# A change to a kernel

A Trainium2 kernel in raw Bass. Each change is traced through the code before it is run; then its result is given, and at the end why.

## The inputs

From the reference program:

~~~python
D_MODEL = 1024
BATCH = 1
SEQ = 128
DEPTH = 1
DEC_BATCH = 1
DEC_SEQ = 512
PAST_LEN = 128
GRID_W = 64
EPS = 1e-6
POOL_WIDTH = 256
POOL_GROUPS = 4
POOL_WINDOWS = (2, 4, 8, 16)
HYENA_WIDTH = 256
HYENA_BANDS = 16
HYENA_EMB = 1 + 2 * HYENA_BANDS
HYENA_FFN = 64
SCONV_WIDTH = 256
NA_HEADS = 8
NA_HEAD_DIM = 64
NA_WIDTH = NA_HEADS * NA_HEAD_DIM
NA_ROWS = 8
NA_COLS = 16
QBLK_COLS = 16
KBLK_COLS = 32
CTX_QBLK = 128
N_BRANCH = 4
IN_WIDTH = POOL_WIDTH + 3 * HYENA_WIDTH + 3 * SCONV_WIDTH + 3 * NA_WIDTH
MOE_GROUPS = 4
MOE_EXPERTS_PER_GROUP = 8
MOE_TOP_K = 2
MOE_D_FF = 256
kernel_name = 'hybrid_dit_step'
~~~

The reference program's inputs, by name, type and shape:

~~~text
x_prompt: float32 [1, 128, 1024]
x_sample: float32 [1, 512, 1024]
cache_k: float32 [1, 1, 128, 8, 64]
cache_v: float32 [1, 1, 128, 8, 64]
c: float32 [1, 1024]
c_ctx: float32 [1024]
w_ada: float32 [1, 1024, 6144]
b_ada: float32 [1, 6144]
norm_mix: float32 [1, 1024]
w_in: float32 [1, 1024, 3328]
w_gate: float32 [1, 1024, 4096]
b_gate: float32 [1, 4096]
pool_w: float32 [1, 4, 64, 64]
pool_scale: float32 [1, 256]
hyena_conv: float32 [1, 3, 768]
hyena_f1: float32 [1, 33, 64]
hyena_fb1: float32 [1, 64]
hyena_f2: float32 [1, 64, 64]
hyena_fb2: float32 [1, 64]
hyena_f3: float32 [1, 64, 256]
hyena_freq: float32 [1, 64]
hyena_decay: float32 [1, 256]
hyena_bias: float32 [1, 256]
sconv_w: float32 [1, 3, 256]
na_rpb: float32 [1, 8, 15, 31]
w_br_a: float32 [1, 256, 1024]
w_br_b: float32 [1, 256, 1024]
w_br_c: float32 [1, 256, 1024]
w_br_d: float32 [1, 512, 1024]
w_out: float32 [1, 1024, 1024]
norm_ffn: float32 [1, 1024]
w_route_group: float32 [1, 1024, 4]
b_route_group: float32 [1, 4]
w_route_exp: float32 [1, 4, 1024, 8]
b_route_exp: float32 [1, 4, 8]
w_e_gate: float32 [1, 4, 8, 1024, 256]
w_e_up: float32 [1, 4, 8, 1024, 256]
w_e_down: float32 [1, 4, 8, 256, 1024]
norm_final: float32 [1024]
~~~

## The kernel

This version passes the check below. Parts that the changes do not touch are left out, as marked.

~~~python
from contextlib import ExitStack
import numpy as np
import concourse.bass as bass
from concourse import mybir
F32 = mybir.dt.float32
U32 = mybir.dt.uint32
I32 = mybir.dt.int32
ALU = mybir.AluOpType
ACT = mybir.ActivationFunctionType
AX = mybir.AxisListType
P = 128
D = 1024
KD = D // P
TC, TL = 128, 512
T = TC + TL
NT = T // P
GRID_W = 64
HEADS, HD = 8, 64
NG, NE, FF = 4, 8, 256
EXPERTS = NG * NE
EPS = 1e-6
SCALE = HD ** -0.5
NEG = -1e30
PAD = 8
CPAD = PAD
LPAD = PAD + TC + PAD
WPAD = LPAD + TL + PAD
NBL, NBC = 3 * TL // 4, 3 * TC // 4
RPB_R, RPB_C = 15, 31
BROWS = 14
RPB_PAD = 64
CAP = 112
BLOCKS = -(-T // CAP)
NPAIR = 2 * T
NOV = 16
W0 = 384
CW_ = 256
CHUNKS = [256, 512, 768, 1024, 1280, 1536, 0, 1792, 2048, 2304, 2560, 2816, 3072]
V_CHUNKS = (11, 12)
CHUNK_OF = {at // P + i: c for c, at in enumerate(CHUNKS) if c < 11 for i in range(2)}
SLOT = {t: n % 8 for n, t in enumerate([2, 3, 4, 5, 6, 7, 8, 9, 10, 11, 12, 13, 0, 1])}
BRANCHES = [(0, 0, 2), (2, 2, 2), (1, 1, 2), (3, 3, 4)]
def layout(items):
    at, out = 0, {}
    for name, n in items:
        out[name] = (at, at + n)
        at += n
    out["_"] = (0, at)
    return out
CB = layout([("ident", P), ("ones", P), ("before", P), ("window", GRID_W), ("negdist", NT), ("gid", NG),
             ("eid", NE), ("slot0", EXPERTS), ("pair", 2 * NT), ("invwin", 2), ("edge", 2 * 4 * PAD),
             ("eps", 1), ("thr", BLOCKS - 1), ("blk", 2 * (BLOCKS - 1)), ("iota", NOV), ("nopair", 1)])
CV = layout([("b_ada", 48), ("norm_mix", 8), ("b_gate", 32), ("norm_ffn", 8), ("pool_scale", 2),
             ("hyena_bias", 2), ("hyena_conv", 18), ("sconv_w", 6)])
CW = layout([("c", 16), ("fb1", 1), ("fb2", 1), ("freq", 1)])
def constants():
    f = np.float32
    blob = np.zeros((P, CB["_"][1]), f)
    def put(name, v):
        blob[:v.shape[0], CB[name][0]:CB[name][1]] = v
    i = np.arange(P)
    put("ident", np.eye(P))
    put("ones", np.ones((P, P)))
    put("before", i[:, None] < i[None, :])
    qc, kc = i[:, None] % GRID_W, np.arange(GRID_W)[None, :]
    ws = np.clip(qc - 8, 0, GRID_W - 16)
    put("window", np.where((kc >= ws) & (kc < ws + 16), 0.0, NEG))
    dist = np.concatenate([np.abs(np.arange(TC) - TC // 2) / (TC / 2), np.abs(np.arange(TL) - TL // 2) / (TL / 2)])
    put("negdist", -dist.reshape(NT, P).T)
    put("gid", np.tile(np.arange(NG) - 64.0, (P, 1)))
    put("eid", np.tile(np.arange(NE) - 64.0, (P, 1)))
    put("slot0", np.tile(np.arange(EXPERTS) * float(T), (P, 1)))
    put("pair", np.stack([s * T + t * P + i for s in range(2) for t in range(NT)], 1))
    win = np.array([[2, 8], [4, 16]])[i // 64]
    put("invwin", 1.0 / win)
    edge = np.ones((P, 2, 4, PAD))
    for s, L in enumerate((TC, TL)):
        for side in range(2):
            t = np.arange(PAD) + side * (L - PAD)
            w = win[:, :, None]
            cnt = np.clip(t - w // 2 + w, 0, L) - np.clip(t - w // 2, 0, L)
            edge[:, :, 2 * s + side] = w / cnt
    put("edge", edge.reshape(P, -1))
    put("eps", np.full((P, 1), EPS))
    put("thr", np.tile(CAP * (np.arange(BLOCKS - 1) + 1.0), (P, 1)))
    e, b = i[:32, None], np.arange(BLOCKS - 1)[None, :] + 1
    put("blk", np.stack([e + 0 * b, e * T + b * CAP], 2).reshape(32, -1))
    put("iota", np.tile(np.arange(NOV), (P, 1)))
    put("nopair", np.full((P, 1), 2.0 * NPAIR))
    def odd_dft(L):
        n = 3 * L // 2
        a = 2 * np.pi * ((2 * np.arange(n // 2)[None, :] + 1) * np.arange(n)[:, None] % (2 * n)) / (2 * n)
        fwd = np.concatenate([np.cos(a[:L]), -np.sin(a[:L])], 1)
        b = a[L // 2:L // 2 + L].T * 1.0
        inv = np.concatenate([np.cos(b), -np.sin(b)], 0) * (2.0 / n)
        return fwd.astype(f), inv.astype(f)
# ... lines 97 to 103 left out
    def embed(L):
        t = np.arange(L, dtype=f)
        w = f(2.0 * np.pi / L) * t
        bands = np.linspace(1e-4, 15, 16, dtype=f)
        a = (w[:, None] * bands).astype(f)
        return np.concatenate([(t / f(L - 1))[:, None], np.cos(a), -np.sin(a)], 1).T
# ... lines 110 to 151 left out
STEPS = make_steps()
AT = {s: n for n, s in enumerate(STEPS)}
# ... lines 154 to 169 left out
RING, HELD = 4, 2
SLOTF = 2048
LAST = {}
# ... lines 173 to 175 left out
LOADS = list(LAST.items())
# ... lines 177 to 183 left out
def job(m):
    n = m // 2
    return 2 * (n // NT) + m % 2, n % NT
def build(nc, I, O):
    with ExitStack() as ctx:
        def sb(name, n, parts=P, dt=F32):
            return ctx.enter_context(nc.sbuf_tensor(name, [parts, n], dt))
        def sem(name):
            return ctx.enter_context(nc.semaphore(name))
# ... lines 193 to 197 left out
        scT = sb("scT", 16)
        small = sb("small", 64)
        ssq, rms, rstd = small[:, 10:15], small[:, 15:20], small[:, 20:25]
        negmax, expsum, rowmax, rsum = small[:, 25:27], small[:, 27:29], small[:, 29:31], small[:, 31:33]
        nrm = small[:, 33:37]
        a1 = small[:, 38:54].rearrange("p (k m) -> p k m", k=2)
        RA = sb("hT_region", KD * T)
        RR = sb("ring_region", (RING + HELD) * SLOTF)
        RY = sb("mixer_region", 6 * T)
        RQ = sb("qkv_region", 12 * T)
        RP = sb("padded_region", 8 * WPAD)
        RD = sb("dft_region", 8 * NBL + 2 * NBC + 6 * TL + 2 * TC)
        RB = sb("bias_region", 2 * BROWS * GRID_W)
        RH = sb("hyena_region", 8800)
        def c_(name, parts=P):
            return cb[0:parts, CB[name][0]:CB[name][1]]
        def v_(name):
            return colv[:, CV[name][0]:CV[name][1]]
        ident = c_("ident")
        hT = RA[:, :].rearrange("p (k t) -> p k t", k=KD)
        ring = [RR[:, SLOTF * s:SLOTF * (s + 1)] for s in range(RING + HELD)]
# ... lines 219 to 237 left out
        def ada_row(c):
            return adr[0 if c < 4 else 1 if c < 10 else 2][c % 2]
        FLt = RD[:, 0:fl_n].rearrange("p (k f) -> p k f", k=4)
        FC = RD[:, fl_n:fl_n + 2 * NBC]
        il = fl_n + 2 * NBC
        IL = RD[:, il:il + 6 * TL].rearrange("p (k t) -> p k t", k=6)
        IC = RD[:, il + 6 * TL:il + 6 * TL + 2 * TC].rearrange("p (k t) -> p k t", k=2)
        merged = RD[:, 0:KD * T].rearrange("p (k t) -> p k t", k=KD)
        UF = RH[:, 0:2560].rearrange("p (t c) -> p t c", t=NT)
# ... lines 247 to 270 left out
        pwb = ctx.enter_context(nc.sbuf_tensor("pool_w_blocks", [P, 2, P], F32))
        wA = small[:, 0:5]
        wB = small[:, 5:10]
        wroute = RP[:, 0:KD * 36].rearrange("p (k n) -> p k n", k=KD)
        rbias = RP[:, 288:324]
        lg = RP[:, 324:504].rearrange("p (t n) -> p t n", t=NT)
        b0 = 504
        def take(n):
            nonlocal b0
            b0 += n
            return RP[:, b0 - n:b0]
# ... lines 282 to 295 left out
        idxrow = take(P)
        idx = RB[:, 0:EXPERTS + 1]
        idxo = RB[:, 64:66]
        fin_n = RH[:, 2 * D:3 * D]
        pair_ps = [ctx.enter_context(nc.psum_tensor(f"pair{i}", [P, 1024], F32)) for i in range(4)]
        rows_d = nc.dram_tensor("mod_rows", [64, P], F32, kind="Internal").ap()
        hid_d = nc.dram_tensor("h2_pairs", [NPAIR, D], F32, kind="Internal").ap()
        out_d = nc.dram_tensor("moe_pairs", [NPAIR, D], F32, kind="Internal").ap()
        rpb_d = nc.dram_tensor("rpb_by_column", [HEADS * RPB_R, GRID_W, GRID_W], F32, kind="Internal").ap()
        list_d = nc.dram_tensor("slot_lists", [EXPERTS * T, 1], F32, kind="Internal").ap()
        psum_full = [sem(f"psum_full{i}") for i in range(4)]
        psum_free = [sem(f"psum_free{i}") for i in range(4)]
        ring_full = [sem(f"ring_full{i}") for i in range(RING + HELD)]
        blob_in, vecs_in, x_in, filt_in, dft_in, cache_in, bias01_in, bias_in, pw_in, route_in, nfin_in = (
            sem(n) for n in ("blob_in", "vecs_in", "x_in", "filt_in", "dft_in", "cache_in", "bias01_in", "bias_in",
                             "pw_in", "route_in", "nfin_in"))
        rows_out, rows_in, list_init, list_out, idx_in = (
            sem(n) for n in ("rows_out", "rows_in", "list_init", "list_out", "idx_in"))
        rpb_out, cond_in, g2_out, g2_in = sem("rpb_out"), sem("cond_in"), sem("g2_out"), sem("g2_in")
        h2_out = [sem(f"h2_out{i}") for i in range(2)]
        x_again, kv_out, y_out = sem("x_again"), sem("kv_out"), sem("y_out")
        dve_own, act_own, pool_own = sem("dve_own"), sem("act_own"), sem("pool_own")
        (vec_done, scT_done, ssq_done, rms_done, xn_done, mod1_done, sin_in, sin_out, env_done, filt_done,
         abs_done, conv_done, u_done, hs_done, ysp_done, ya_pooled, yb_done, yc_done, padded_read, bias_ready01,
         bias_ready, exp_in, exp_out, merged_add, orow_done, mod_done, x1_done, ssq2_done, rms2_done,
         h2a_done, h2_done, gexp_in, gexp_out, mask_done, slots_done, flags_done, sel_done, list_ready) = (
            sem(n) for n in ("vec_done", "scT_done", "ssq_done", "rms_done", "xn_done", "mod1_done", "sin_in",
                             "sin_out", "env_done", "filt_done", "abs_done", "conv_done", "u_done", "hs_done",
                             "ysp_done", "ya_pooled", "yb_done", "yc_done", "padded_read", "bias_ready01",
                             "bias_ready", "exp_in", "exp_out", "merged_add", "orow_done", "mod_done",
                             "x1_done", "ssq2_done", "rms2_done", "h2a_done", "h2_done", "gexp_in", "gexp_out",
                             "mask_done", "slots_done", "flags_done", "sel_done", "list_ready"))
        def ps(step):
            return pair_ps[AT[step] % 4]
        def computed(eng, step):
            eng.wait_ge(psum_full[AT[step] % 4], AT[step] // 4 + 1)
        def drained(eng, step):
            eng.wait_ge(psum_free[AT[step] % 4], AT[step] // 4 + 1)
        def frees(ins, step):
            ins.then_inc(psum_free[AT[step] % 4], 1)
        def loaded(eng, name):
            slot, nth, _ = PLACE[name]
            eng.wait_ge(ring_full[slot], 16 * nth)
            return ring[slot]
        class Own:
            def __init__(self, eng, s):
                self.eng, self.s, self.n = eng, s, 0
            def put(self, ins):
                self.n += 1
                ins.then_inc(self.s, 1)
            def wait(self):
                self.eng.wait_ge(self.s, self.n)
            def link(self, ins):
                self.put(ins)
                self.wait()
        wsets = [(RA[:, 0:2048], RA[:, 2048:4096], RD[:, 0:2048]),
                 (RD[:, 2048:4096], RD[:, 4096:6144], RH[:, 6144:8192]),
                 (RR[:, 0:2048], RR[:, 2048:4096], RR[:, 4096:6144]),
                 (RR[:, 6144:8192], RR[:, 8192:10240], RR[:, 10240:12288])]
        wsets = [(a.rearrange("p (k f) -> p k f", k=KD), b.rearrange("p (k f) -> p k f", k=KD),
                  c.rearrange("p (k n) -> p k n", k=2)) for a, b, c in wsets]
        SETS = len(wsets)
        BUFS = 4
        xg = [RY[0:CAP, 0:D], RY[0:CAP, D:2 * D], RQ[0:CAP, D:2 * D], RH[0:CAP, 3 * D:4 * D]]
        sil = [RY[:, 2 * D + 256 * i:2 * D + 256 * (i + 1)].rearrange("p (f b) -> p f b", f=2) for i in range(2)]
        hid = [RY[:, 2 * D + 512 + 256 * i:2 * D + 512 + 256 * (i + 1)].rearrange("p (f b) -> p f b", f=2)
               for i in range(2)]
        xgT = [RP[:, D * i:D * (i + 1)].rearrange("p (k b) -> p k b", k=KD) for i in range(2)]
        yg = [RP[0:CAP, 2 * D:3 * D], RP[0:CAP, 3 * D:4 * D], RH[0:CAP, 4 * D:5 * D], RH[0:CAP, 5 * D:6 * D]]
        w_full = [sem(f"expert_weights{i}") for i in range(SETS)]
        xg_full = [sem(f"gathered{i}") for i in range(BUFS)]
        y_sent = [sem(f"scattered{i}") for i in range(BUFS)]
        xT_full, xT_free, gu_full, gu_free, dn_full, dn_free, sil_done = (
            sem(n) for n in ("moe_x_turned", "moe_x_drained", "moe_up_full", "moe_up_free", "moe_down_full",
                             "moe_down_free", "moe_silu_done"))
        scatters_done = sem("scatters_done")
        ov_idx_in, ov_idx_ready = sem("further_idx_in"), sem("further_idx_ready")
        ov_w = sem("further_weights")
        MX, MG, MD = pair_ps[0], pair_ps[1], pair_ps[2]
        fin_d = [RR[:, 2 * D * i:2 * D * (i + 1)].rearrange("p (s d) -> p s d", s=2) for i in range(2)]
        fin_in = [sem(f"pair_rows_in{i}") for i in range(2)]
        fin_sq, fin_rms, fin_done = sem("final_sq"), sem("final_rms"), sem("final_done")
        block = ctx.enter_context(nc.Block())
        def n_further(eng):
            eng.wait_ge(list_ready, 1)
            return eng.value_load(ovi[0:1, 2 * NOV:2 * NOV + 1].bitcast(I32), min_val=0, max_val=NOV)
        @block.sync
        def _(sp):
            w_in, w_gate, w_out, w_ada = I["w_in"][0], I["w_gate"][0], I["w_out"][0], I["w_ada"][0]
            sp.dma_start(cb[:, :], I["blob"]).then_inc(blob_in, 16)
            for name, _ in LOADS:
                at_slot, _, reader = PLACE[name]
                if reader:
                    computed(sp, reader)
                slot, landed = ring[at_slot], ring_full[at_slot]
                if name[0] in ("branch", "wout"):
                    src = w_out if name[0] == "wout" else [I["w_br_a"], I["w_br_c"], I["w_br_b"], I["w_br_d"]][name[1]][0]
                    at = 2 * P * name[-1]
                    sp.dma_start(slot.rearrange("p (k n) -> p k n", k=2),
                                 src[at:at + 2 * P, :].rearrange("(k p) n -> p k n", p=P)
                                 ).then_inc(landed, 16)
                else:
                    if name[0] == "ada":
                        src, at = w_ada, 512 * name[1] + CW_ * name[2]
                    elif name[0] == "win":
                        src, at = w_in, CHUNKS[name[1]]
                    else:
                        src, at = w_gate, D * BRANCHES[name[1]][1] + CW_ * name[2]
                    sp.dma_start(slot.rearrange("p (k n) -> p k n", k=KD),
                                 src[:, at:at + CW_].rearrange("(k p) n -> p k n", p=P)
                                 ).then_inc(landed, 16)
                if name == ("ada", 1, 1):
                    sp.dma_start(xrow[:, 0, :], I["x_prompt"][0]).then_inc(x_in, 16)
                    sp.dma_start(xrow[:, 1:NT, :], I["x_sample"][0].rearrange("(t p) d -> p t d", p=P)
                                 ).then_inc(x_in, 16)
                if name == ("branch", 3, 1):
                    computed(sp, ("O", 4 * NT - 1))
                    sp.wait_ge(kv_out, 32)
                    sp.dma_start(x1[:, 0, :], I["x_prompt"][0]).then_inc(x_again, 16)
                    sp.dma_start(x1[:, 1:NT, :], I["x_sample"][0].rearrange("(t p) d -> p t d", p=P)
                                 ).then_inc(x_again, 16)
            wg = I["w_e_gate"].rearrange("l g e (k p) f -> (l g e) p k f", p=P)
            wu = I["w_e_up"].rearrange("l g e (k p) f -> (l g e) p k f", p=P)
            wd = I["w_e_down"].rearrange("l g e (k p) n -> (l g e) p k n", p=P)
            def load_expert(e, s, done):
                for dst, src in zip(wsets[s], (wg, wu, wd)):
                    sp.dma_start(dst, src[e] if isinstance(e, int) else
                                 src[bass.ds(e, 1)].rearrange("a p k n -> (a p) k n")).then_inc(done, 16)
            computed(sp, ("route", NT - 1))
            load_expert(0, 0, w_full[0])
            sp.wait_ge(h2_done, NT)
            load_expert(1, 1, w_full[1])
            computed(sp, ("ada", 11))
# ... lines 429 to 436 left out
            with sp.If(n > 0):
                with sp.Fori(0, n) as i:
                    sp.wait_ge(dn_full, EXPERTS + i)
                    e = sp.value_load(ovi[0:1, bass.ds(i, 1)].bitcast(I32), min_val=0, max_val=EXPERTS - 1)
                    load_expert(e, 0, ov_w)
            sp.wait_ge(scatters_done, 1)
            for t in range(NT):
                if t >= 2:
# ... lines 445 to 455 left out
        def _(pool):
            own = Own(pool, pool_own)
            own.put(pool.memset(vrows[1], 0.0))
            own.put(pool.memset(pwb[:], 0.0))
            pool.wait_ge(pool_own, 2)
            for name, src in (("b_ada", I["b_ada"][0].rearrange("(r c) -> r c", c=P)),
# ... lines 462 to 485 left out
            def load_bias(h, done):
                for half in range(2):
                    at = h * RPB_R + 1 - half
                    src = rpb_d[at:at + BROWS].rearrange("r q c -> q r c")
                    pool.dma_start(bias[h][64 * half:64 * half + 64, :].rearrange("p (s c) -> p s c", s=BROWS),
                                   src).then_inc(done, 16)
            def mask_bias(h):
                w = c_("window").unsqueeze(1).to_broadcast([P, BROWS, GRID_W])
                b = bias[h].rearrange("p (s c) -> p s c", s=BROWS)
                return pool.tensor_tensor(b, b, w, ALU.add)
# ... lines 496 to 514 left out
            def mod_rows():
                computed(pool, ("O", 4 * NT - 1))
                drained(pool, ("rows",))
                pool.dma_start(rows_d[16:64, :], junk[0:48, 0:P]).then_inc(rows_out, 16)
                pool.wait_ge(rows_out, 16)
                rv = rows_d.rearrange("(i k) c -> i (k c)", k=KD)
                for i in range(2, 8):
                    pool.dma_start(rowb[:, i, :], rv[i].partition_broadcast(P)).then_inc(rows_in, 16)
            def router_weights():
                pool.dma_start(wroute[:, :, 0:NG], I["w_route_group"][0].rearrange("(k p) n -> p k n", p=P)
                               ).then_inc(route_in, 16)
                for g in range(NG):
                    pool.dma_start(wroute[:, :, NG + NE * g:NG + NE * (g + 1)],
                                   I["w_route_exp"][0, g].rearrange("(k p) n -> p k n", p=P)).then_inc(route_in, 16)
                pool.dma_start(rbias[:, 0:NG], I["b_route_group"][0].partition_broadcast(P)).then_inc(route_in, 16)
                pool.dma_start(rbias[:, NG:36], I["b_route_exp"][0].rearrange("g e -> (g e)").partition_broadcast(P)
                               ).then_inc(route_in, 16)
            for b in range(1, 4):
                if b == 3:
                    mod_rows()
                    router_weights()
                for dj in range(KD):
                    drained(pool, ("br", b, dj))
                    pool.tensor_tensor(merged[:, dj, :], merged[:, dj, :], gtmp, ALU.add).then_inc(merged_add, 1)
            for t in range(NT):
                k = 0 if t == 0 else 1
                pool.wait_ge(h2a_done, t + 1)
                if t == 0:
                    pool.wait_ge(rows_in, 96)
                pool.tensor_tensor(h2row[:, t % 2, :], h2row[:, t % 2, :], rowb[:, 6 + k, :], ALU.add
                                   ).then_inc(h2_done, 1)
                pool.wait_ge(h2_done, t + 1)
                for s in range(2):
                    pool.dma_start(hid_d[s * T + t * P:s * T + (t + 1) * P, :], h2row[:, t % 2, :]
                                   ).then_inc(h2_out[t % 2], 16)
            pool.dma_start(fin_n, I["norm_final"].partition_broadcast(P)).then_inc(nfin_in, 16)
            for t in range(NT):
                computed(pool, ("hT", t))
            for u in range(2, BUFS):
                own.put(pool.memset(xg[u], 0.0))
            pool.wait_ge(slots_done, 1)
            pool.wait_ge(list_init, 16)
            for n in range(2 * NT):
                pool.indirect_dma_start(list_d, bass.IndirectOffsetOnAxis(ap=slotu[:, n:n + 1].bitcast(U32), axis=0),
                                        c_("pair")[:, n:n + 1], None).then_inc(list_out, 16)
            pool.wait_ge(list_out, 32 * NT)
            pool.dma_start(idxrow[0:EXPERTS, 0:CAP],
                           list_d.rearrange("(e t) a -> e (t a)", e=EXPERTS)[:, 0:CAP]).then_inc(idx_in, 16)
            def gather(e, b, idx_ap):
                pool.indirect_dma_start(xg[b], None, hid_d, bass.IndirectOffsetOnAxis(ap=idx_ap, axis=0),
                                        bounds_check=NPAIR - 1, oob_is_err=False).then_inc(xg_full[b], 16)
            def scatter(b, idx_ap):
                pool.indirect_dma_start(out_d, bass.IndirectOffsetOnAxis(ap=idx_ap, axis=0), yg[b], None,
                                        bounds_check=NPAIR - 1, oob_is_err=False).then_inc(y_sent[b], 16)
            idxu = idx.bitcast(U32)
            drained(pool, ("turn",))
            pool.wait_ge(h2_out[0], 32 * 3)
            pool.wait_ge(h2_out[1], 32 * 2)
            pool.wait_ge(pool_own, own.n)
            for e in range(BUFS):
                gather(e, e, idxu[0:CAP, e:e + 1])
            def block_of(e, u):
                if e + BUFS <= EXPERTS:
                    pool.wait_ge(xT_full, e + 1)
                    gather(e + BUFS, u, idxu[0:CAP, e + BUFS:e + BUFS + 1])
                pool.wait_ge(dn_free, e + 1)
                scatter(u, idxu[0:CAP, e:e + 1])
            drained(pool, ("rows2",))
            pool.dma_start(rows_d[0:16, :], g2rows).then_inc(g2_out, 16)
            pool.wait_ge(g2_out, 16)
            for i in range(2):
                pool.dma_start(rowb[:, i, :],
                               rows_d[KD * i:KD * (i + 1), :].rearrange("k c -> (k c)").partition_broadcast(P)
                               ).then_inc(g2_in, 16)
            for e in range(EXPERTS):
                block_of(e, e % BUFS)
            still = small[:, 55:56]
            def step_over():
                pool.tensor_tensor(still, still, still, ALU.add)
            pool.memset(still, 0.0)
            n = n_further(pool)
            for u in range(BUFS):
                pool.wait_ge(y_sent[u], 16 * EXPERTS // BUFS)
            with pool.If(n > 0):
                with pool.Fori(0, n) as i:
                    at = pool.value_load(ovi[0:1, bass.ds(i + NOV, 1)].bitcast(I32), min_val=0,
                                         max_val=EXPERTS * T - CAP)
                    pool.dma_start(idxo[0:CAP, 0:1], list_d[bass.ds(at, CAP), :]).then_inc(ov_idx_in, 16)
                    pool.wait_ge(ov_idx_ready, i + 1)
                    step_over()
                    gather(0, 0, idxo[0:CAP, 1:2].bitcast(U32))
                    pool.wait_ge(dn_free, i + (EXPERTS + 1))
                    step_over()
                    scatter(0, idxo[0:CAP, 1:2].bitcast(U32))
                    pool.wait_ge(y_sent[0], i * 16 + (16 * EXPERTS // BUFS + 16))
            pool.sem_inc(scatters_done, 1)
        @block.scalar
        def _(act):
            own = Own(act, act_own)
            act.wait_ge(pool_own, 1)
            act.dma_start(vrows[1][0:8, :], I["c_ctx"].rearrange("(r c) -> r c", c=P)).then_inc(cond_in, 16)
            act.dma_start(vrows[1][8:16, :], I["c"][0].rearrange("(r c) -> r c", c=P)).then_inc(cond_in, 16)
            for n, name in enumerate(("hyena_fb1", "hyena_fb2", "hyena_freq")):
                act.dma_start(vrows[1][16 + n:17 + n, 0:64], I[name]).then_inc(cond_in, 16)
            def squares():
                act.wait_ge(x_in, 32)
                for t in range(NT):
                    own.put(act.activation(RA[:, D * t:D * (t + 1)], xrow[:, t, :], ACT.Square,
                                           accum_out=ssq[:, t:t + 1]))
                own.wait()
                act.activation(rms, ssq, ACT.Sqrt, bias=c_("eps"), scale=1.0 / D).then_inc(rms_done, 1)
            def vec(i):
                st = ("vec", i)
                computed(act, st)
                n = (CV if i == 0 else CW)["_"][1]
                frees(act.activation((colv if i == 0 else colw)[:, 0:n], ps(st)[:, 0:n], ACT.Copy), st)
                if i == 1:
                    drained(act, st)
                    act.activation(scT[:, :], colw[:, 0:16], ACT.Silu).then_inc(scT_done, 1)
            def p_tile(t):
                st = ("p", t)
                if t < 14:
                    s = SLOT[t]
                    if t == 10:
                        act.wait_ge(conv_done, 6)
                    computed(act, st)
                    own.put(act.activation(pt[:, s, CPAD:CPAD + TC], ps(st)[:, W0:W0 + TC], ACT.Copy))
                    frees(act.activation(pt[:, s, LPAD:LPAD + TL], ps(st)[:, W0 + TC:1024], ACT.Copy), st)
                else:
                    j = t - 14
                    dst = qT[:, j, :] if j < 4 else kT[:, j - 4, :]
                    computed(act, st)
                    frees(act.activation(dst, ps(st)[:, W0:1024], ACT.Copy), st)
            for st in STEPS:
                k = st[0]
                if k == "vec":
                    vec(st[1])
                elif k == "ada":
                    c = st[1]
                    computed(act, st)
                    if c in (4, 5):
# ... lines 656 to 663 left out
                elif k == "f3" and st[1] == 0:
                    act.wait_ge(filt_in, 80)
                    for t in range(NT):
                        act.activation(env[:, t, :], decay, ACT.Exp, scale=c_("negdist")[:, t:t + 1]
                                       ).then_inc(env_done, 1)
                elif k == "p":
# ... lines 670 to 729 left out
                elif k == "out":
                    t = st[1]
                    act.wait_ge(x1_done, t + 1)
                    own.link(act.activation(junk, x1[:, t, :], ACT.Square, accum_out=ssq[:, t:t + 1]))
                    act.activation(rms[:, t:t + 1], ssq[:, t:t + 1], ACT.Sqrt, bias=c_("eps"), scale=1.0 / D
                                   ).then_inc(ssq2_done, 1)
                elif k == "hT":
# ... lines 737 to 744 left out
            def turned(e, u, first=False):
                act.wait_ge(xT_full, e + 1)
                if not first:
                    act.wait_ge(gu_full, e - 1)
                act.activation(xgT[u % 2][:, :, 0:CAP], MX[:, :].rearrange("p (k b) -> p k b", k=KD)[:, :, 0:CAP],
                               ACT.Copy).then_inc(xT_free, 1)
            def silu(e, u, first=False):
                act.wait_ge(gu_full, e + 1)
                if not first:
                    act.wait_ge(gu_free, e - 1)
                act.activation(sil[u % 2][:, :, 0:CAP],
                               MG[:, 0:512].rearrange("p (f b) -> p f b", f=4)[:, 0:2, 0:CAP], ACT.Silu
                               ).then_inc(sil_done, 1)
            turned(0, 0, True)
# ... lines 759 to 771 left out
            for t in range(NT):
                act.wait_ge(fin_sq, t + 1)
                own.link(act.activation(junk, x1[:, t, :], ACT.Square, accum_out=ssq[:, t:t + 1]))
                act.activation(rms[:, t:t + 1], ssq[:, t:t + 1], ACT.Sqrt, bias=c_("eps"), scale=1.0 / D
                               ).then_inc(fin_rms, 1)
        @block.vector
        def _(dve):
            own = Own(dve, dve_own)
            link, put = own.link, own.put
            ts, tt, stt = dve.tensor_scalar, dve.tensor_tensor, dve.scalar_tensor_tensor
            put(dve.memset(RP[:, :], 0.0))
            def normalise():
                dve.wait_ge(rms_done, 1)
                link(dve.reciprocal(rstd, rms))
                for t in range(NT):
                    ts(xrow[:, t, :], xrow[:, t, :], rstd[:, t:t + 1], None, ALU.mult).then_inc(xn_done, 1)
            def conv3(dst, src, w):
                n = WPAD - 2 * PAD
                link(ts(dst[:, PAD:PAD + n], src[:, PAD - 1:PAD - 1 + n], w[0], None, ALU.mult))
                link(stt(dst[:, PAD:PAD + n], src[:, PAD:PAD + n], w[1], dst[:, PAD:PAD + n], ALU.mult, ALU.add))
                return stt(dst[:, PAD:PAD + n], src[:, PAD + 1:PAD + 1 + n], w[2], dst[:, PAD:PAD + n], ALU.mult,
                           ALU.add)
            def both(ap):
                return (ap[:, CPAD:CPAD + TC], ap[:, LPAD:LPAD + TL])
# ... lines 796 to 815 left out
                def taps(r):
                    return [w[:, 6 * k + r:6 * k + r + 1] for k in range(3)]
# ... lines 818 to 826 left out
            def short_conv(c):
                for t in (8 + c, 10 + c, 12 + c):
                    drained(dve, ("p", t))
                xc, bg, cg = (pt[:, SLOT[t + c], :] for t in (8, 10, 12))
                w = v_("sconv_w")
                link(tt(xc, xc, cg, ALU.mult))
                link(conv3(cg, xc, [w[:, 2 * k + c:2 * k + c + 1] for k in range(3)]))
                for s, d in enumerate((yT[:, 4 + c, 0:TC], yT[:, 4 + c, TC:T])):
                    tt(d, both(bg)[s], both(cg)[s], ALU.mult).then_inc(yc_done, 1)
            def pool_mixer(j):
                drained(dve, ("p", j))
                u = pt[:, SLOT[j], :]
                A, B = cvt[:, 0, :], cvt[:, 1, :]
# ... lines 840 to 846 left out
                else:
# ... lines 848 to 850 left out
                    link(dve.tensor_copy(A[half, 8:WPAD - 8], B[half, 8:WPAD - 8]))
                e = c_("edge").rearrange("p (j s c) -> p j s c", j=2, s=4)
                for s, at in enumerate((CPAD, CPAD + TC - PAD, LPAD, LPAD + TL - PAD)):
                    put(tt(A[:, at:at + PAD], A[:, at:at + PAD], e[:, j, s, :], ALU.mult))
                own.wait()
                for s, d in enumerate((pooled[:, j, 0:TC], pooled[:, j, TC:T])):
                    stt(d, both(A)[s], c_("invwin")[:, j:j + 1], both(u)[s], ALU.mult, ALU.subtract
                        ).then_inc(ya_pooled, 1)
            def spectrum(kt):
# ... lines 860 to 877 left out
            def hyena_out(c):
                st = ("idft", c)
                computed(dve, st)
                outs = (yT[:, 2 + c, 0:TC], yT[:, 2 + c, TC:T])
                put(ts(outs[0], ps(st)[:, W0:W0 + TC], nrm[:, 2 * c:2 * c + 1], None, ALU.mult))
                frees(ts(outs[1], ps(st)[:, W0 + TC:1024], nrm[:, 2 * c + 1:2 * c + 2], None, ALU.mult), st)
                drained(dve, st)
                for s in range(2):
                    put(stt(outs[s], both(uc[:, c, :])[s], v_("hyena_bias")[:, c:c + 1], outs[s], ALU.mult, ALU.add))
                own.wait()
                put(tt(outs[0], outs[0], both(x0[:, c, :])[0], ALU.mult))
                tt(outs[1], outs[1], both(x0[:, c, :])[1], ALU.mult).then_inc(yb_done, 1)
# ... lines 890 to 913 left out
            def attention_out(n):
                st = ("O", n)
                computed(dve, st)
                dve.wait_ge(exp_out, 2 * n + 2)
                if n:
                    drained(dve, ("O", n - 1))
                link(dve.reciprocal(rsum, expsum))
                if n >= 1:
                    computed(dve, ("OT", n - 1))
                put(ts(orow[:, 0:HD], ps(st)[:, 0:HD], rsum[:, 0:1], None, ALU.mult))
                frees(ts(orow[:, HD:P], ps(st)[:, HD:P], rsum[:, 1:2], None, ALU.mult), st)
# ... lines 925 to 937 left out
            def ada_columns(c):
                st = ("adaT", c)
                computed(dve, st)
                b = v_("b_ada")[:, 4 * c:4 * c + 4].unsqueeze(2).to_broadcast([P, 4, 2])
                if c == 0:
                    drained(dve, ("vec", 0))
                frees(tt(ada[:, 8 * c:8 * c + 8].rearrange("p (m k) -> p m k", k=2),
                         ps(st)[:, 0:8].rearrange("p (m k) -> p m k", k=2), b, ALU.add), st)
            def col(part, k):
                return ada[:, 16 * part:16 * part + 16].rearrange("p (m k) -> p k m", k=2)[:, k, :]
            for st in STEPS:
# ... lines 949 to 990 left out
                elif k == "p" and st[1] in (0, 1):
                    pool_mixer(st[1])
                    if st[1] == 1:
                        dve.wait_ge(ya_pooled, 4)
                        dve.wait_ge(yc_done, 4)
                        dve.memset(small[:, 54:55], 0.0).then_inc(padded_read, 1)
                elif k == "S":
                    softmax(st[1])
# ... lines 999 to 1043 left out
                elif k == "pos":
# ... lines 1045 to 1047 left out
                    def first_max(vals, top, n, ids, scratch, out):
                        link(dve.tensor_reduce(top, vals, AX.X, ALU.max))
                        link(tt(out, vals, top.unsqueeze(2).to_broadcast([P, NT, n]), ALU.is_equal))
                        idb = ids.unsqueeze(1).to_broadcast([P, NT, n])
                        link(tt(scratch, out, idb, ALU.mult))
                        link(dve.tensor_reduce(r5[11], scratch, AX.X, ALU.min))
                        link(tt(out, r5[11].unsqueeze(2).to_broadcast([P, NT, n]), idb, ALU.is_equal))
                    first_max(gl, r5[0], NG, c_("gid"), gx[0], gx[2])
                    link(tt(gx[0], gl, r5[0].unsqueeze(2).to_broadcast([P, NT, NG]), ALU.subtract))
                    for t in range(NT):
                        put(tt(m32[:, t], el[:, t], gx[2][:, t, :].unsqueeze(2).to_broadcast([P, NG, NE]), ALU.mult))
                    own.wait()
                    link(tt(ex[0], m32[:, :, 0, :], m32[:, :, 1, :], ALU.add))
                    link(tt(ex[0], ex[0], m32[:, :, 2, :], ALU.add))
                    link(tt(ex[0], ex[0], m32[:, :, 3, :], ALU.add))
                    first_max(ex[0], r5[1], NE, c_("eid"), ex[4], ex[1])
                    link(stt(ex[3], ex[1], -3e38, ex[0], ALU.mult, ALU.add))
                    first_max(ex[3], r5[2], NE, c_("eid"), ex[4], ex[2])
                    tt(r5[3], r5[2], r5[1], ALU.subtract).then_inc(gexp_in, 1)
                    for t in range(NT):
                        g = gx[2][:, t, :].unsqueeze(2).to_broadcast([P, NG, NE])
                        put(tt(selA[:, t], ex[1][:, t, :].unsqueeze(1).to_broadcast([P, NG, NE]), g, ALU.mult))
                        put(tt(selB[:, t], ex[2][:, t, :].unsqueeze(1).to_broadcast([P, NG, NE]), g, ALU.mult))
                    own.wait()
                    flat = "p t g e -> p (t g e)"
                    tt(m32.rearrange(flat), selA.rearrange(flat), selB.rearrange(flat), ALU.add
                       ).then_inc(mask_done, 1)
                    dve.wait_ge(gexp_out, 1)
                    link(dve.tensor_reduce(r5[5], gx[1], AX.X, ALU.add))
                    link(ts(r5[6], r5[4], 1.0, None, ALU.add))
                    link(tt(r5[7], r5[5], r5[6], ALU.mult))
                    link(dve.reciprocal(wA, r5[7]))
                    put(tt(wB, wA, r5[4], ALU.mult))
                    computed(dve, st)
                    frees(tt(posb, ps(st)[:, 0:160].rearrange("p (t n) -> p t n", t=NT),
                             c_("slot0").unsqueeze(1).to_broadcast([P, NT, EXPERTS]), ALU.add), st)
                    drained(dve, st)
                    for s, sel in enumerate((selA, selB)):
                        sel3 = sel.rearrange("p t g e -> p t (g e)")
                        link(tt(sel3, sel3, posb, ALU.mult))
                        put(dve.tensor_reduce(slotf[:, NT * s:NT * (s + 1)], sel3, AX.X, ALU.add))
                    own.wait()
                    dve.tensor_copy(slotu.bitcast(U32), slotf).then_inc(slots_done, 1)
                elif k == "count":
                    computed(dve, st)
                    nb = BLOCKS - 1
                    frees(tt(fl5[0:32, 0:nb], ps(st)[0:32, 0:1].to_broadcast([32, nb]), c_("thr", 32), ALU.is_gt), st)
                    drained(dve, st)
                    dve.tensor_reduce(cnt[0:32, 0:1], fl5[0:32, 0:nb], AX.X, ALU.add).then_inc(flags_done, 1)
                elif k == "further":
                    computed(dve, st)
                    nb = BLOCKS - 1
                    link(dve.tensor_copy(cnt[0:32, 1:2], ps(st)[0:32, 0:1]))
                    frees(dve.tensor_copy(ovr[0:1, 2 * NOV:2 * NOV + 1], ps(st)[0:1, 8:9]), st)
                    for b in range(nb):
                        link(ts(ovs[0:32, NOV * b:NOV * (b + 1)], c_("iota", 32), float(b), cnt[0:32, 1:2],
                                ALU.subtract, ALU.is_equal))
                        ts(ovs[0:32, NOV * b:NOV * (b + 1)], ovs[0:32, NOV * b:NOV * (b + 1)], fl5[0:32, b:b + 1],
                           None, ALU.mult).then_inc(sel_done, 1)
                elif k == "lists":
                    computed(dve, st)
                    frees(dve.tensor_copy(ovr[0:1, 0:2 * NOV], ps(st)[0:1, 0:2 * NOV]), st)
                    drained(dve, st)
                    drained(dve, ("further",))
                    dve.tensor_copy(ovi[0:1, :].bitcast(I32), ovr[0:1, :]).then_inc(list_ready, 1)
                elif k == "turn":
                    computed(dve, st)
                    frees(dve.tensor_copy(idx.bitcast(U32)[0:CAP, 0:EXPERTS], ps(st)[0:CAP, 0:EXPERTS]), st)
            def hidden(e, u, first=False):
                dve.wait_ge(sil_done, e + 1)
                if not first:
                    dve.wait_ge(dn_full, e - 1)
                tt(hid[u % 2][:, :, 0:CAP], MG[:, 512:1024].rearrange("p (f b) -> p f b", f=4)[:, 0:2, 0:CAP],
                   sil[u % 2][:, :, 0:CAP], ALU.mult).then_inc(gu_free, 1)
            def result(e, u, i, first=False):
                dve.wait_ge(dn_full, e + 1)
                if not first:
                    dve.wait_ge(y_sent[u], i * 16)
                dve.tensor_copy(yg[u], MD[0:CAP, :]).then_inc(dn_free, 1)
            hidden(0, 0, True)
            for e in range(1, BUFS):
                hidden(e, e % 2, e < 2)
                result(e - 1, e - 1, 0, True)
            hidden(BUFS, 0)
            result(BUFS - 1, BUFS - 1, 0, True)
            with dve.Fori(1, EXPERTS // BUFS - 1) as i:
                for u in range(BUFS):
                    hidden(i * BUFS + (u + 1), (u + 1) % 2)
                    result(i * BUFS + u, u, i)
            last = EXPERTS // BUFS - 1
            for u in range(BUFS):
                if u < BUFS - 1:
                    hidden(last * BUFS + u + 1, (u + 1) % 2)
                result(last * BUFS + u, u, last)
            n = n_further(dve)
            with dve.If(n > 0):
                with dve.Fori(0, n) as i:
                    dve.wait_ge(ov_idx_in, i * 16 + 16)
                    dve.tensor_copy(idxo[0:CAP, 1:2].bitcast(U32), idxo[0:CAP, 0:1]).then_inc(ov_idx_ready, 1)
                    hidden(i + EXPERTS, 0)
                    dve.wait_ge(dn_full, i + (EXPERTS + 1))
                    dve.wait_ge(y_sent[0], i * 16 + 16 * EXPERTS // BUFS)
                    dve.tensor_copy(yg[0], MD[0:CAP, :]).then_inc(dn_free, 1)
            dve.wait_ge(nfin_in, 16)
            dve.wait_ge(g2_in, 32)
            for t in range(NT):
                kind = 0 if t == 0 else 1
                a, b = fin_d[t % 2][:, 0, :], fin_d[t % 2][:, 1, :]
                dve.wait_ge(fin_in[t % 2], 32 * (t // 2 + 1))
                link(ts(a, a, wA[:, t:t + 1], None, ALU.mult))
                link(stt(a, b, wB[:, t:t + 1], a, ALU.mult, ALU.add))
                link(tt(a, a, rowb[:, kind, :], ALU.mult))
                tt(x1[:, t, :], x1[:, t, :], a, ALU.add).then_inc(fin_sq, 1)
                dve.wait_ge(fin_sq, t + 1)
                dve.wait_ge(fin_rms, t + 1)
                link(dve.reciprocal(rstd[:, t:t + 1], rms[:, t:t + 1]))
                stt(x1[:, t, :], x1[:, t, :], rstd[:, t:t + 1], fin_n, ALU.mult, ALU.mult).then_inc(fin_done, 1)
        @block.tensor
        def _(pe):
            mm = pe.matmul
            def wide(ps_, lhsT, rhs, start, stop, m=P):
                mm(ps_[0:m, W0:W0 + TC], lhsT, rhs[:, 0:TC], start=start, stop=stop)
                return mm(ps_[0:m, W0 + TC:1024], lhsT, rhs[:, TC:T], start=start, stop=stop)
            def turn(out, in_, n=P):
                return pe.transpose(out, in_, ident[0:n, 0:n])
            def attention_s(m):
                h, t = job(m)
                a, j = HD * (h % 2), h // 2
                q = qT[a:a + HD, j, P * t:P * (t + 1)]
                keys = kT[a:a + HD, j, 0:TC] if t == 0 else ckT[a:a + HD, j, :]
                ins = mm(p_[:, W0:W0 + TC], q, keys, start=True, stop=True)
                if t:
                    ins = mm(p_[:, W0 + TC:1024], q, kT[a:a + HD, j, TC:T], start=True, stop=True)
                return ins
            for n, st in enumerate(STEPS):
# ... lines 1183 to 1203 left out
                elif k == "nrm":
                    pe.wait_ge(abs_done, 2)
                    for c in range(2):
                        for kind, tl in enumerate(((0,), (1, 2, 3, 4))):
                            for t in tl:
                                ins = mm(p_[:, 2 * c + kind:2 * c + kind + 1], env[:, t, P * c:P * (c + 1)],
                                         c_("ones")[:, 0:1], start=(t == tl[0]), stop=(t == tl[-1]))
                elif k == "ada":
                    if st[1] == 0:
# ... lines 1213 to 1364 left out
                elif k == "pos":
                    pe.wait_ge(mask_done, 1)
                    for t in range(NT):
                        for t2 in range(t + 1):
                            ins = mm(p_[:, EXPERTS * t:EXPERTS * (t + 1)], c_("before") if t2 == t else c_("ones"),
                                     m32[:, t2].rearrange("p g e -> p (g e)"), start=(t2 == 0), stop=(t2 == t))
                elif k == "count":
                    for t in range(NT):
                        ins = mm(p_[0:EXPERTS, 0:1], m32[:, t].rearrange("p g e -> p (g e)"), c_("ones")[:, 0:1],
                                 start=(t == 0), stop=(t == NT - 1))
                elif k == "further":
                    pe.wait_ge(flags_done, 1)
                    mm(p_[0:32, 0:1], c_("before")[0:32, 0:32], cnt[0:32, 0:1], start=True, stop=True)
                    ins = mm(p_[0:1, 8:9], cnt[0:32, 0:1], c_("ones")[0:32, 0:1], start=True, stop=True)
                elif k == "lists":
                    nb = BLOCKS - 1
                    pe.wait_ge(sel_done, nb)
                    ids = c_("blk", 32).rearrange("p (b i) -> p b i", i=2)
                    for i in range(2):
                        for b in range(nb):
                            ins = mm(p_[0:1, NOV * i:NOV * (i + 1)], ids[:, b, i:i + 1],
                                     ovs[0:32, NOV * b:NOV * (b + 1)], start=(b == 0), stop=(b == nb - 1))
                elif k == "turn":
                    pe.wait_ge(idx_in, 16)
                    ins = turn(p_[0:CAP, 0:EXPERTS], idxrow[0:EXPERTS, 0:CAP], EXPERTS)
                ins.then_inc(psum_full[n % 4], 1)
            for st in STEPS[-4:]:
                drained(pe, st)
            def turn_x(e, u, arrivals):
                pe.wait_ge(xg_full[u], arrivals)
                if not isinstance(e, int) or e:
                    pe.wait_ge(xT_free, e)
                for kt in range(KD):
                    ins = turn(MX[:, P * kt:P * kt + CAP], xg[u][:, P * kt:P * (kt + 1)], CAP)
                ins.then_inc(xT_full, 1)
            def up(e, u, s, arrived, weights, turned):
                pe.wait_ge(arrived, weights)
                pe.wait_ge(xT_free, turned)
                if not isinstance(e, int) or e:
                    pe.wait_ge(gu_free, e)
                for g, w in enumerate(wsets[s][0:2]):
                    for f in range(2):
                        for kt in range(KD):
                            ins = mm(MG[:, 512 * g + P * f:512 * g + P * f + CAP], w[:, kt, P * f:P * (f + 1)],
                                     xgT[u][:, kt, 0:CAP], start=(kt == 0), stop=(kt == KD - 1))
                ins.then_inc(gu_full, 1)
            def down(e, u, s):
                pe.wait_ge(gu_free, e + 1)
                if not isinstance(e, int) or e:
                    pe.wait_ge(dn_free, e)
                for half in range(2):
                    for f in range(2):
                        ins = mm(MD[0:CAP, 512 * half:512 * (half + 1)], hid[u][:, f, 0:CAP],
                                 wsets[s][2][:, f, 512 * half:512 * (half + 1)], start=(f == 0), stop=(f == 1))
                ins.then_inc(dn_full, 1)
            turn_x(0, 0, 16)
            for e in range(SETS):
                up(e, e % 2, e, w_full[e], 48, e + 1)
                turn_x(e + 1, (e + 1) % BUFS, 16 * ((e + 1) // BUFS + 1))
                if e:
                    down(e - 1, (e - 1) % 2, e - 1)
            with pe.Fori(1, EXPERTS // SETS) as i:
                for s in range(SETS):
                    e = i * SETS + s
                    up(e, s % 2, s, w_full[s], i * 48 + 48, e + 1)
                    turn_x(e + 1, (s + 1) % BUFS, i * 16 + 16 * ((s + 1) // BUFS + 1))
                    down(i * SETS + (s - 1), (s - 1) % 2, (s - 1) % SETS)
            down(EXPERTS - 1, (EXPERTS - 1) % 2, SETS - 1)
            n = n_further(pe)
            with pe.If(n > 0):
                with pe.Fori(0, n) as i:
                    turn_x(i + (EXPERTS + 1), 0, i * 16 + 16 * (EXPERTS // BUFS + 2))
                    up(i + EXPERTS, 0, 0, ov_w, i * 48 + 48, i + (EXPERTS + 2))
                    down(i + EXPERTS, 0, 0)
    return nc
_INS = ["x_prompt", "x_sample", "cache_k", "cache_v", "c", "c_ctx", "w_ada", "b_ada", "norm_mix", "w_in", "w_gate",
# ... lines 1441 to 1444 left out
_OUTS = [(1, TC, D), (1, TL, D), (1, 1, TC, HEADS, HD), (1, 1, TC, HEADS, HD)]
def kernel(**inputs):
# ... lines 1447 to 1456 left out
    for name, a in given.items():
        arrays[f"in_{name}"] = a
        aps[name] = nc.dram_tensor(f"in_{name}", a.shape, _mybir.dt.from_np(a.dtype), kind="ExternalInput").ap()
    outs = [nc.dram_tensor(f"out_{i}", shape, F32, kind="ExternalOutput").ap() for i, shape in enumerate(_OUTS)]
# ... lines 1461 to 1464 left out
~~~

## The check

Each version is built for the chip and then run in the instruction-level simulator with its race detector on. The run must end, and the outputs must be finite and agree with the reference within bounds. A version can fail by a data race, a semaphore race, a deadlock, NaN or inf, wrong values, a read of memory that it has not written, or a refusal by the build. The simulator fills memory that was never written with NaN and refuses most reads of bytes that still belong to an earlier tile.

## Change 1, to the kernel above

~~~diff
--- before.py
+++ after.py
@@ -29,7 +29,7 @@
 RPB_R, RPB_C = 15, 31
 BROWS = 14
 RPB_PAD = 64
-CAP = 112
+CAP = 80
 BLOCKS = -(-T // CAP)
 NPAIR = 2 * T
 NOV = 16
@@ -368,7 +368,7 @@
         xT_full, xT_free, gu_full, gu_free, dn_full, dn_free, sil_done = (
             sem(n) for n in ("moe_x_turned", "moe_x_drained", "moe_up_full", "moe_up_free", "moe_down_full",
                              "moe_down_free", "moe_silu_done"))
-        scatters_done = sem("scatters_done")
+        scatters_done, pool_steps = sem("scatters_done"), sem("pool_steps")
         ov_idx_in, ov_idx_ready = sem("further_idx_in"), sem("further_idx_ready")
         ov_w = sem("further_weights")
         MX, MG, MD = pair_ps[0], pair_ps[1], pair_ps[2]
@@ -588,13 +588,12 @@
                                ).then_inc(g2_in, 16)
             for e in range(EXPERTS):
                 block_of(e, e % BUFS)
-            still = small[:, 55:56]
             def step_over():
-                pool.tensor_tensor(still, still, still, ALU.add)
-            pool.memset(still, 0.0)
+                pool.sem_inc(pool_steps, 1)
             n = n_further(pool)
             for u in range(BUFS):
                 pool.wait_ge(y_sent[u], 16 * EXPERTS // BUFS)
+            pool.wait_ge(xg_full[0], 16 * (EXPERTS // BUFS + 1))
             with pool.If(n > 0):
                 with pool.Fori(0, n) as i:
                     at = pool.value_load(ovi[0:1, bass.ds(i + NOV, 1)].bitcast(I32), min_val=0,
@@ -1112,6 +1111,8 @@
                     dve.tensor_copy(ovi[0:1, :].bitcast(I32), ovr[0:1, :]).then_inc(list_ready, 1)
                 elif k == "turn":
                     computed(dve, st)
+                    put(dve.tensor_copy(idx.bitcast(U32)[:, EXPERTS:EXPERTS + 1], c_("nopair")))
+                    own.wait()
                     frees(dve.tensor_copy(idx.bitcast(U32)[0:CAP, 0:EXPERTS], ps(st)[0:CAP, 0:EXPERTS]), st)
             def hidden(e, u, first=False):
                 dve.wait_ge(sil_done, e + 1)
~~~

### Trace

1. The hunks in order.
   - `CAP = 80` alters `BLOCKS`, `thr`, `blk`, the row counts of `xg`, `yg` and `idxo`, the list columns, and the sizes of `fl5` and `ovs`.
   - `pool_steps` is a new semaphore.
   - `step_over` becomes `pool.sem_inc(pool_steps, 1)`; the `still` column `small[:, 55:56]` and its memset go.
   - Pool gains a wait for `xg_full[0]` at 16 * 9 = 144.
   - In "turn", VectorE writes `idx[:, 32:33]` from `nopair`, then waits on its own counter.

2. Block arithmetic: `BLOCKS` was ceil(640/112) = 6 and is now 8, so `nb` goes from 5 to 7. `thr` holds 80..560 and `blk` holds `e*640 + 80*b` for b = 1..7. For e = 31, b = 7 the start is 19840 + 560 = 20400, exactly `EXPERTS * T - CAP`, so `value_load` and the 80-row read stay in bounds.

3. Can further blocks exceed `NOV` = 16? An expert that needs k further blocks holds at least 80k + 1 pairs, and the total is 1280. Sixteen would need more than 1280, so the maximum is 15 and the one-hot over `iota` suffices.

4. Flag counts: `sel_done` is incremented once per b, seven times, and PE waits for `nb` = 7. Products accumulate with `start=(b == 0)`, `stop=(b == 6)`, and the two groups run one after the other in disjoint columns. Both sides derive from `BLOCKS`.

5. Space: `thr` and `blk` add 6 columns to `cb`, 24 bytes. Some SBUF declarations are left out, so the total cannot be formed; the growth is small. The `take` lines for `fl5` and `ovs` are also left out. If they follow `nb`, RP offsets move by 4 + 32 columns out of 5312.

6. Do the shifted RP tiles meet `xgT` or `yg`? The expert tiles are written only after gathers, and Pool first passes `drained(pool, ("turn",))`. "turn" is the last list step in VectorE's branch order and consumes `idxrow`; the list scratch is finished there. Where `ovi` sits is not printed.

7. Expert shapes: the transpose of `xg[u]` takes 80 partitions with `ident[0:80, 0:80]` into `MX[:, P*kt:P*kt+80]`. `up` streams 80 columns and `down` writes `MD[0:80, 512*half:...]`, one bank each. All partition starts remain 0. The list transpose is [32, 80] into [80, 32], copied to `idx[0:80, 0:32]`.

8. The new copy: `c_("nopair")` is [128, 1] fp32 with value 2560, and the output is [128, 1] uint32 in SBUF, the same kind of conversion as its neighbour. Could column 32 still serve as bias? `computed(dve, ("turn",))` follows the attention steps, and the neighbouring copy already overwrites columns 0..31 of that region. `put` raises `own.n` by one and `own.wait()` waits for that count; the VectorE expert loops use no `own`, so later static counts remain right. VectorE completes this write before the copy that frees "turn", hence before Pool's gathers.

9. Who reads column 32? At e = 28, `gather(32, 0, idxu[0:80, 32:33])`. Every index is 2560 > 1279, so `oob_is_err=False` skips the rows and `xg[0]` keeps its old data. No scatter uses that column.

10. Can the new wait hang? Buffer 0 receives gathers 0, 4, ..., 28 and 32: nine times 16 is 144. PE's last trip, i = 7, s = 3, waits for 7*16 + 32 = 144 as well. All nine are issued before Pool's wait, and no further gather can increment early, so the meeting is exact.

11. Does `step_over` lose an order? Its old result was read by nobody but itself. `pool_steps` has no waiter and one incrementing engine. The waits `ov_idx_ready >= i + 1` and `dn_free >= i + 33` stay in Pool's stream before gather and scatter, and those semaphores are attached to VectorE copies. The DMA page of the Trainium skill says any semaphore wait for a DMA happens on the issuing sequencer before dispatch, so the ALU filler is not what makes the data visible. `sem_inc` on Pool is already a used form.

12. Further loop: on trip 0 the gather takes `xg_full[0]` to 160, and PE waits 16*10 = 160; on trip 1 both are 176. `xg[0]` is free: `dn_free` 32 follows `down(31)`, issued after `turn_x(32)`, and the skill's TensorE page says matmuls complete in program order. `y_sent[0]` reaches 144 after trip 0, Pool's exact wait, before `idxo` is reloaded; VectorE waits 128 before reusing `yg[0]`. On trip 14, the largest possible last trip, `y_sent[0]` reaches 368, again exact.

13. Weighing: the smaller block may run the further loop more often, but its counts hold. The riskiest new access is the write of `idx[:, 32:33]` over the old bias region, closed by `computed(dve, st)` before it and by `own.wait()` with the freeing copy after it. The forecast is a pass, with remaining doubt in the unprinted allocations.

Verdict before the run: it passes the check (chance of passing: 83 in 100).

### Result

The version passed the check.

## Why change 1 passed

A near version failed with a data race:

~~~text
RaceCondition: Single-core race (core 0)
READ(small) without proper synchronization with prior op WRITE(small) which is Pool instruction #191, but this READ is only synchronized with Pool instructions through #111.
Prior Instruction I-779 :  PL Memset out=[dt.float32@small_set+55:[[64, 128], [1, 1]]] mode=Const constant=0 
Current Instruction I-822 :  PL TensorTensor wait:S[further_idx_ready]>=R[Pool_tmp_819] out=[dt.float32@small_set+55:[[64, 128], [1, 1]]] in=[dt.float32@small_set+55:[[64, 128], [1, 1]], dt.float32@small_set+55:[[64, 128], [1, 1]]] op=AluOpType.add 
~~~

From that version to this one:

~~~diff
--- before.py
+++ after.py
@@ -369,5 +369,5 @@
             sem(n) for n in ("moe_x_turned", "moe_x_drained", "moe_up_full", "moe_up_free", "moe_down_full",
                              "moe_down_free", "moe_silu_done"))
-        scatters_done = sem("scatters_done")
+        scatters_done, pool_steps = sem("scatters_done"), sem("pool_steps")
         ov_idx_in, ov_idx_ready = sem("further_idx_in"), sem("further_idx_ready")
         ov_w = sem("further_weights")
@@ -589,11 +589,10 @@
             for e in range(EXPERTS):
                 block_of(e, e % BUFS)
-            still = small[:, 55:56]
             def step_over():
-                pool.tensor_tensor(still, still, still, ALU.add)
-            pool.memset(still, 0.0)
+                pool.sem_inc(pool_steps, 1)
             n = n_further(pool)
             for u in range(BUFS):
                 pool.wait_ge(y_sent[u], 16 * EXPERTS // BUFS)
+            pool.wait_ge(xg_full[0], 16 * (EXPERTS // BUFS + 1))
             with pool.If(n > 0):
                 with pool.Fori(0, n) as i:
@@ -1113,4 +1112,6 @@
                 elif k == "turn":
                     computed(dve, st)
+                    put(dve.tensor_copy(idx.bitcast(U32)[:, EXPERTS:EXPERTS + 1], c_("nopair")))
+                    own.wait()
                     frees(dve.tensor_copy(idx.bitcast(U32)[0:CAP, 0:EXPERTS], ps(st)[0:CAP, 0:EXPERTS]), st)
             def hidden(e, u, first=False):
~~~

The easiest place to break was Pool's code around the further loop. The near version's message names it: I-779 is `pool.memset(still, 0.0)` and I-822 is the `pool.tensor_tensor(still, still, still, ALU.add)` in `step_over`. The memset is Pool instruction #191, while the read is synchronized only through #111. No semaphore was attached to the memset, and a wait on `further_idx_ready` does not cover it. The rule, from the message, is that Pool's program order does not count as synchronization.

In this version `step_over` is `pool.sem_inc(pool_steps, 1)`. It touches no memory, nothing waits on `pool_steps`, and the memset is gone, so the pair cannot arise.

The same lines stand in the passing kernel. Their protection there was likely `with pool.If(n > 0)`: with `CAP = 112` the body probably did not run, and with 80 rows per block the near run reached it. The value of `n` is not printed.

Both instructions start at the same partition and cover 128, so each Q7 core reads only what it wrote. The skill's GPSIMD page warns of partitions a different core wrote. The message is stricter than that page, and `still` feeds no output.

The other edits are consistent: `nopair` gives column 32 the index 2560, above 1279, and `xg_full[0]` reaches 9 * 16 = 144.

On a chip. No chip run of this version is shown, and a pass in the simulator leaves that open.

The trace in hindsight. The forecast was right.

Step 11 came nearest to deciding: it saw that the old sum "was read by nobody but itself" and that `pool_steps` has no waiter. It did not see that the removed memset and add formed an unordered pair on Pool, so the main reason for the edit was missed.

Step 12 holds on recount: 160 and 176 on both sides, and 14 * 16 + 144 = 368. Its `dn_free` chain already orders `xg[0]` before the further gathers, so the added wait for 144 is a second guard.

Steps 5 and 6 leaned on unprinted allocations and on `make_steps`; the pass settles for the simulator that they do not break this run. Trip 14 is not known to have run.

To carry over. When a smaller block size makes a guarded loop start running, check each Pool instruction in its body for a read of bytes that an earlier Pool instruction wrote with no semaphore between them. The checker does not take Pool's program order as that ordering.
